# A change to a kernel

A Trainium2 kernel in Tile. Each change is traced through the code before it is run; then its result is given, and at the end why.

## The inputs

From the reference program:

~~~python
D_MODEL = 2048
BATCH = 1
SEQ = 256
DEPTH = 2
N_MIXERS = 2
N_FOX = (DEPTH + 1) // 2
N_SWA = DEPTH // 2
Q_BLOCK = 128
FOX_HEADS = 16
FOX_HEAD_DIM = D_MODEL // FOX_HEADS
FOX_WIDTH = FOX_HEADS * FOX_HEAD_DIM
SWA_HEAD_DIM = 64
SWA_Q_HEADS = D_MODEL // SWA_HEAD_DIM
SWA_KV_HEADS = SWA_Q_HEADS // 8
SWA_GROUP = SWA_Q_HEADS // SWA_KV_HEADS
SWA_WINDOW = 128
ROPE_THETA = 500000.0
ROPE_DIM = SWA_HEAD_DIM // 4
D_FF = 5632
CONV_WIDTH = 3
DEEPNORM_ALPHA = (2.0 * DEPTH) ** 0.25
DEEPNORM_BETA = (8.0 * DEPTH) ** -0.25
LN_EPS = 1e-5
ADA_SCALE = 0.2
MAX_POS_OFFSET = 4096
kernel_name = "hybrid_fox_swa_sink_convffn_deepnorm_adaln"
_drawn_inputs = setup_inputs
def setup_inputs(seed: int = 0) -> dict:
    key = jax.random.key(seed)
    ks = jax.random.split(key, 20)
    f32 = jnp.float32
    n = lambda k, shape, s: (jax.random.normal(k, shape, f32) * s)
    D = D_MODEL
    x = n(ks[0], (BATCH, SEQ, D), 1.0)
    c = n(ks[1], (BATCH, D), 1.0)
    offset = jax.random.randint(ks[2], (BATCH, 1), 0, MAX_POS_OFFSET, dtype=jnp.int32)
    positions = (offset + jnp.arange(SEQ, dtype=jnp.int32)[None, :]).astype(jnp.int32)
    fox_w_in = n(ks[3], (N_FOX, D, 3 * FOX_WIDTH + FOX_HEADS), D ** -0.5)
    fox_b_f = n(ks[4], (N_FOX, FOX_HEADS), 0.1)
    fox_w_o = n(ks[5], (N_FOX, FOX_WIDTH, D), FOX_WIDTH ** -0.5 * DEEPNORM_BETA)
    swa_w_in = n(ks[6], (N_SWA, D, (SWA_Q_HEADS + 2 * SWA_KV_HEADS) * SWA_HEAD_DIM), D ** -0.5)
    swa_sinks = n(ks[7], (N_SWA, SWA_Q_HEADS), 0.5)
    swa_w_o = n(ks[8], (N_SWA, SWA_Q_HEADS * SWA_HEAD_DIM, D), (SWA_Q_HEADS * SWA_HEAD_DIM) ** -0.5 * DEEPNORM_BETA)
    ada_w = n(ks[9], (DEPTH, D, 6 * D), ADA_SCALE * D ** -0.5)
    ada_b = n(ks[10], (DEPTH, 6 * D), 0.02)
    ffn_w_up = n(ks[11], (DEPTH, D, 2 * D_FF), D ** -0.5)
    ffn_conv_w = n(ks[12], (DEPTH, CONV_WIDTH, 2 * D_FF), CONV_WIDTH ** -0.5)
    ffn_conv_b = n(ks[13], (DEPTH, 2 * D_FF), 0.02)
    ffn_w_down = n(ks[14], (DEPTH, D_FF, D), D_FF ** -0.5 * DEEPNORM_BETA)
    ln_mix_g = 1.0 + n(ks[15], (DEPTH, D), 0.02)
    ln_mix_b = n(ks[16], (DEPTH, D), 0.02)
    ln_ffn_g = 1.0 + n(ks[17], (DEPTH, D), 0.02)
    ln_ffn_b = n(ks[18], (DEPTH, D), 0.02)
    return {"x": x, "c": c, "positions": positions,
            "fox_w_in": fox_w_in, "fox_b_f": fox_b_f, "fox_w_o": fox_w_o,
            "swa_w_in": swa_w_in, "swa_sinks": swa_sinks, "swa_w_o": swa_w_o,
            "ada_w": ada_w, "ada_b": ada_b,
            "ffn_w_up": ffn_w_up, "ffn_conv_w": ffn_conv_w, "ffn_conv_b": ffn_conv_b, "ffn_w_down": ffn_w_down,
            "ln_mix_g": ln_mix_g, "ln_mix_b": ln_mix_b, "ln_ffn_g": ln_ffn_g, "ln_ffn_b": ln_ffn_b}
def setup_inputs(seed=0):
    import zlib
    import numpy as np
    out = dict(_drawn_inputs(seed))
    spreads = {}
    factors = {'fox_b_f': 6.275, 'swa_sinks': 8.0, 'ada_b': 2.834, 'ffn_conv_b': 6.378}
    for name, (base, spread) in spreads.items():
        noise = np.random.default_rng([zlib.crc32(name.encode()), seed]).standard_normal(out[name].shape)
        drawn = base * np.exp(spread * noise) if base else spread * noise
        out[name] = __import__('jax').numpy.asarray(drawn.astype(out[name].dtype))
    for name, factor in factors.items():
        out[name] = (out[name] * factor).astype(out[name].dtype)
    return out
~~~

## The kernel

This version passes the check below. Parts that the changes do not touch are left out, as marked.

~~~python
import math
from contextlib import ExitStack
import numpy as np
import concourse.bass as bass
import concourse.tile as tile
from concourse import mybir
from concourse._compat import with_exitstack
F32 = mybir.dt.float32
F32R = mybir.dt.float32r
I32 = mybir.dt.int32
AF = mybir.ActivationFunctionType
ALU = mybir.AluOpType
AX = mybir.AxisListType
P = 128
D = 2048
S = 256
NT = S // P
KC = D // P
DEPTH = 2
FH = 16
FW = 2048
SQ = 32
SKV = 4
SG = SQ // SKV
DH2 = 64
DFF = 5632
CW = 3
ALPHA = (2.0 * DEPTH) ** 0.25
EPS = 1e-5
ROPE_DIM = 16
ROPE_THETA = 500000.0
NEG = -1.0e30
WB = 512
UK = 4
@with_exitstack
def hybrid_trunk(ctx: ExitStack, tc: tile.TileContext, a: dict, out: bass.AP):
    nc = tc.nc
    if []:
        ctx.enter_context(tc.manual_schedule(engines={getattr(mybir.EngineType, e) for e in []}))
    f32 = lambda t: t.bitcast(F32)
    cst = ctx.enter_context(tc.tile_pool(name="cst", bufs=1))
    wp = ctx.enter_context(tc.tile_pool(name="wp", bufs=10))
    hl = ctx.enter_context(tc.tile_pool(name="hl", bufs=4))
    gp = ctx.enter_context(tc.tile_pool(name="gp", bufs=24))
    tp = ctx.enter_context(tc.tile_pool(name="tp", bufs=4))
    sp = ctx.enter_context(tc.tile_pool(name="sp", bufs=4))
    psp = ctx.enter_context(tc.tile_pool(name="psp", bufs=8, space=bass.MemoryType.PSUM))
    def wtile(name="w"):
        return wp.tile([P, 2, WB], F32, tag="w", name=name)
    def gtile(name="g"):
        return gp.tile([P, 2, S], F32R, tag="g", name=name)
    def ttile(name="t"):
        return tp.tile([P, 2 * S], F32, tag="t", name=name)
    def bank(name="sm"):
        return psp.tile([P, 512], F32, tag="ps", name=name)
    def w_banks():
        return [bank("ws").rearrange("p (a s) -> p a s", a=2) for _ in range(2)]
    def x_banks():
        return [bank("xs") for _ in range(NT)]
    def mm(o, lhsT, rhs, start=False, stop=False, **kw):
        return nc.tensor.matmul(o, lhsT, rhs, start=start, stop=stop, **kw)
    def pin(ins, on=True):
        if on:
            tc.keep_in_program_order(ins)
    def split(h, l, src):
        nc.scalar.copy(h, src)
        nc.vector.tensor_tensor(l, src, f32(h), op=ALU.subtract)
    def split_v(h, l, src):
        nc.vector.tensor_copy(h, src)
        nc.vector.tensor_tensor(l, src, f32(h), op=ALU.subtract)
    rows0 = ttile("rows0").rearrange("p (a b) -> p a b", b=P)
    NADA = 6 * KC
# ... lines 73 to 75 left out
    ident = cst.tile([P, P], F32, name="ident")
# ... lines 77 to 79 left out
    ones = cst.tile([P, P], F32, name="ones")
    nc.gpsimd.memset(ones, 1.0)
    mask = cst.tile([P, 3, P], F32, name="mask")
# ... lines 83 to 87 left out
    sel = cst.tile([P, 2, FH], F32, name="sel")
# ... lines 89 to 93 left out
    x = cst.tile([P, NT, D], F32, name="x")
    csil = cst.tile([KC, P], F32, name="csil")
    nc.scalar.activation(csil, rows0[:KC, 0, :], AF.Silu)
    cact = cst.tile([P, KC], F32, name="cact")
# ... lines 98 to 100 left out
    acol = cst.tile([P, DEPTH, NADA], F32, name="acol")
# ... lines 102 to 104 left out
    NF = 2 * DFF // P
    HR = ROPE_DIM // 2
    lcol = cst.tile([P, 4, DEPTH, KC], F32, name="lcol")
    ccol = cst.tile([P, DEPTH, CW + 1, NF], F32, name="ccol")
    sink = cst.tile([P, SQ], F32, name="sink")
    nsink = cst.tile([P, SQ], F32, name="nsink")
    sint = cst.tile([P, NT, HR], F32, name="sint")
    cost = cst.tile([P, NT, HR], F32, name="cost")
    def columns():
        r = ttile("rows").rearrange("p (a b) -> p a b", b=P)
        for l in range(1, DEPTH):
            nc.gpsimd.dma_start(r[:NADA, l, :], adab[l])
        for q, nm in enumerate(("ln_mix_g", "ln_mix_b", "ln_ffn_g", "ln_ffn_b")):
            nc.gpsimd.dma_start(r[q * 32:(q + 1) * 32, 0, :], a[nm].rearrange("l (r p) -> (l r) p", p=P))
        yield
        for l in range(1, DEPTH):
            pt = bank()
            nc.tensor.transpose(pt[:, :NADA], r[:NADA, l, :], ident[:NADA, :NADA])
            yield
            nc.vector.tensor_copy(acol[:, l, :], pt[:, :NADA])
        pt = bank()
        nc.tensor.transpose(pt[:, :P], r[:, 0, :], ident)
        yield
        nc.vector.tensor_copy(lcol.rearrange("p a b c -> p (a b c)"), pt[:, :P])
        for l in range(DEPTH):
            r = ttile("rows").rearrange("p (a b) -> p a b", b=P)
            for j in range(CW):
                nc.gpsimd.dma_start(r[:NF, j, :], a["ffn_conv_w"][l, j].rearrange("(r p) -> r p", p=P))
            nc.gpsimd.dma_start(r[:NF, CW, :], a["ffn_conv_b"][l].rearrange("(r p) -> r p", p=P))
            yield
            pt = bank()
            for j in range(CW + 1):
                nc.tensor.transpose(pt[:, j * NF:(j + 1) * NF], r[:NF, j, :], ident[:NF, :NF])
            yield
            nc.vector.tensor_copy(ccol[:, l].rearrange("p a b -> p (a b)"), pt[:, :(CW + 1) * NF])
    def rotary():
        nc.gpsimd.dma_start(sink, a["swa_sinks"][0].partition_broadcast(P))
        posr = cst.tile([NT, P], I32, name="posr")
        nc.gpsimd.dma_start(posr, a["positions"].rearrange("b (t p) -> (b t) p", p=P))
        yield
        nc.vector.tensor_scalar_mul(nsink, sink, -1.0)
        posf = cst.tile([NT, P], F32, name="posf")
        nc.vector.tensor_copy(posf, posr)
        yield
        pt = bank()
        nc.tensor.transpose(pt[:, :NT], posf, ident[:NT, :NT])
        yield
        posc = cst.tile([P, NT], F32, name="posc")
        nc.vector.tensor_copy(posc, pt[:, :NT])
        inv = [float(np.float32(ROPE_THETA ** (-2.0 * i / ROPE_DIM))) for i in range(HR)]
        ang = cst.tile([P, NT, HR], F32, name="ang")
        for i in range(HR):
            nc.vector.tensor_scalar_mul(ang[:, :, i], posc, inv[i])
        nturn = cst.tile([P, NT, HR], F32, name="nturn")
        nint = cst.tile([P, NT, HR], I32, name="nint")
        nc.vector.tensor_scalar_mul(nturn, ang, 1.0 / (2.0 * math.pi))
        nc.vector.tensor_copy(nint, nturn)
        nc.vector.tensor_copy(nturn, nint)
        c1 = 6.28125
        c2 = float(np.float32(np.floor((2 * math.pi - c1) * 2 ** 21) / 2 ** 21))
        c3 = 2 * math.pi - c1 - c2
        for cc in (c1, c2, c3):
            nc.vector.scalar_tensor_tensor(ang, nturn, -cc, ang, op0=ALU.mult, op1=ALU.add)
        PI = float(np.nextafter(np.float32(math.pi), np.float32(0)))
        nc.vector.tensor_scalar(ang, ang, PI, -PI, op0=ALU.min, op1=ALU.max)
        nc.vector.scalar_tensor_tensor(nturn, ang, -1.0, ang, op0=ALU.mult, op1=ALU.max)
        nc.vector.tensor_scalar(nturn, nturn, -1.0, 0.5 * math.pi, op0=ALU.mult, op1=ALU.add)
        yield
        nc.scalar.activation(sint, ang, AF.Sin)
        nc.scalar.activation(cost, nturn, AF.Sin)
    feeds, post, work = [], [], []
    def then(fn):
        work.append(fn)
        if len(work) == 1 and not ahead[0]:
            settle()
    ahead = [0]
    def settle(left=0):
        while work and (ahead[0] > left or not left):
            f = work.pop(0)
            rest(f, *work)
            f()
    def rest(*items):
        n = 0
        for f in items:
            if f in residuals:
                residuals[f]()
                n += 1
            elif f in weights:
                n += 1
            if n > 2 - (items[0] not in weights):
                return
    residuals, weights = {}, set()
    def defer(gen):
        post.append(gen)
    def run_post():
        for g in list(post):
            if next(g, post) is post:
                post.remove(g)
    def flush():
        while post:
            run_post()
    def stream(wsrc, row0, col, ks, use):
        for kc in ks[::2]:
            r0 = (row0 + kc) * P
            w = wtile()
            pin(nc.sync.dma_start(w, wsrc[r0:r0 + 2 * P, col:col + WB].rearrange("(k p) f -> p k f", p=P)), False)
            h = hl.tile([P, 2, WB], F32R, tag="wh", name="wh")
            l = hl.tile([P, 2, WB], F32R, tag="wl", name="wl")
            pin(nc.scalar.copy(h, w), False)
            def go(kc=kc, h=h, l=l):
                ahead[0] -= 1
                run_post()
                use(kc, h, l)
                if feeds:
                    feeds.pop(0)()
                tick()
            def residual_(w=w, h=h, l=l, go=go):
                pin(nc.vector.tensor_tensor(l, w, f32(h), op=ALU.subtract), False)
                del residuals[go]
            ahead[0] += 1
            weights.add(go)
            residuals[go] = residual_
            work.append(go)
            settle(2)
    def x_mm(ps, kc, h, l, stat, last, first=0, ts=range(NT)):
        for t in ts:
            for i in range(2):
                xh, xl = stat(kc + i, t)
                mm(ps[t], xh, h[:, i, :], start=kc + i == first)
                mm(ps[t], xh, l[:, i, :])
                mm(ps[t], xl, h[:, i, :], stop=kc + i == last)
    def x_mm_end(ps, stat, nk, n):
        kept = []
        def use(kc, h, l):
            end = kc >= nk - 2 * n
            x_mm(ps, kc, h, l, stat, nk - 1, ts=(0,) if end else range(NT))
            if end:
                kept.append((kc, h, l))
            if kc + 2 >= nk:
                for e in kept:
                    x_mm(ps, *e, stat, nk - 1, ts=(1,))
        return use
    def w_mm(ps, kc, h, l, last=KC - 1, first=0):
        for i in range(2):
            for f in range(4):
                o = ps[f // 2][:, f % 2, :]
                wh, wl = h[:, i, f * P:(f + 1) * P], l[:, i, f * P:(f + 1) * P]
                mm(o, wh, hH[:, kc + i, :], start=kc + i == first and f % 2 == 0, skip_group_check=True)
                mm(o, wh, hL[:, kc + i, :], skip_group_check=True)
                mm(o, wl, hH[:, kc + i, :], stop=kc + i == last, skip_group_check=True)
    def x_stationary(wsrc, col, k0, nk, stat, end=0):
        ps = x_banks()
        use = x_mm_end(ps, stat, nk, end) if end else lambda kc, h, l: x_mm(ps, kc, h, l, stat, nk - 1)
        stream(wsrc, k0, col, list(range(nk)), use)
        return ps
    def w_stationary(wsrc, col):
        ps = w_banks()
        stream(wsrc, 0, col, list(range(KC)), lambda kc, h, l: w_mm(ps, kc, h, l))
        return ps
    bg = {"wait": [], "run": [], "n": 0, "at": 0, "gap": 1}
    def later(gens, lag=1):
        bg["wait"].extend((g, lag) for g in gens)
    def step():
        bg["n"] += 1
        for e in list(bg["run"]):
            e[1] += 1
            if e[1] % e[2] == 0 and next(e[0], bg) is bg:
                bg["run"].remove(e)
        if bg["wait"] and bg["n"] >= bg["at"]:
            g, lag = bg["wait"].pop(0)
            bg["at"] = bg["n"] + bg["gap"]
            if next(g, bg) is not bg:
                bg["run"].append([g, 0, lag])
    def drain():
        while bg["wait"] or bg["run"]:
            step()
    def tick():
        ada_tick()
        if not feeds:
            step()
# ... lines 285 to 288 left out
    held = []
    HELD = {(0,4):False,(1,4):False}
    def ada_vector(l, v):
        row = v % 3 == 2
        if (l, v) in HELD and HELD[l, v]:
            q = [cst.tile([P, 512], F32, tag=f"ha{i}", name="ha") for i in range(4)]
            part = lambda c, n: q[c // 512][:, c % 512:c % 512 + n]
            step_ = 512
        else:
            acc = cst.tile([P, D], F32, tag="acc", name="acc")
# ... lines 299 to 315 left out
        if row:
# ... lines 317 to 319 left out
            g = cst.tile([P, D], F32, tag="gate", name="gate")
# ... lines 321 to 327 left out
        ps = []
        def sums():
            ps.append(bank())
            for k in range(KC):
                pin(mm(ps[0][:, k:k + 1], part(k * P, P), ones[:, 0:1], start=True, stop=True))
        def finish():
            cv = cst.tile([P, KC], F32, tag=f"cv{v}", name="cv")
            pin(nc.vector.scalar_tensor_tensor(cv, ps[0][:, :KC], 1.0 if v % 3 else 0.0,
                                               acol[:, l, v * KC:(v + 1) * KC], op0=ALU.add, op1=ALU.add), True)
            cols[l, v] = cv
# ... lines 338 to 346 left out
    def release():
        for s_, _ in held:
            s_()
        for _, f_ in held:
            f_()
        held.clear()
        ada["held"] = False
    def ada_step():
        if ada["gen"] is None:
            if not ada_list or ada.get("held"):
                return
            ada["gen"] = ada_vector(*ada_list.pop(0))
        if next(ada["gen"], ada) is ada:
            ada["gen"] = None
    def ada_tick():
        ada["debt"] += ada["rate"]
        while ada["debt"] >= 1.0:
            ada["debt"] -= 1.0
            ada_step()
    def ada_need(l, v):
        while (l, v) not in cols and (l, v) not in gates and (l, v) not in ready_cols:
            ada_step()
    hH = cst.tile([P, KC, S], F32R, name="hH")
    hL = cst.tile([P, KC, S], F32R, name="hL")
    cst.tile([P, 24], F32, name="gap")
    def mod_turn(k, n=1):
        ps = [bank() for _ in range(n)]
        os = []
        for j in range(2):
            o = ps[j % n][:, j // n * S:(j // n + 1) * S]
            for t in range(NT):
                nc.tensor.transpose(o[:, t * P:(t + 1) * P], x[:, t, (k + j) * P:(k + j + 1) * P], ident)
            os.append(o)
        return os
    def mod_pair(G, B, k, ps, fast=False):
        tmp = ttile()
        if fast:
            for j in range(2):
                o = tmp[:, j * S:(j + 1) * S]
                g, b = G[:, k + j:k + j + 1], B[:, k + j:k + j + 1]
                nc.scalar.activation(hH[:, k + j, :], ps[j], AF.Identity, bias=b, scale=g)
                nc.vector.tensor_scalar(o, ps[j], g, b, op0=ALU.mult, op1=ALU.add)
                nc.vector.tensor_tensor(hL[:, k + j, :], o, f32(hH[:, k + j, :]), op=ALU.subtract)
            return
        nc.scalar.activation(tmp[:, :S], ps[0], AF.Identity, bias=B[:, k:k + 1], scale=G[:, k:k + 1])
        nc.vector.tensor_scalar(tmp[:, S:], ps[1], G[:, k + 1:k + 2], B[:, k + 1:k + 2],
                                op0=ALU.mult, op1=ALU.add)
        split(hH[:, k:k + 2, :], hL[:, k:k + 2, :], tmp.rearrange("p (j s) -> p j s", j=2))
    def hstat(kc, t):
        return hH[:, kc, t * P:(t + 1) * P], hL[:, kc, t * P:(t + 1) * P]
    def modulate(G, B, norm):
        def feed(k):
            if k % 4 == 0:
                norm(k // 4)
            mod_pair(G, B, k, mod_turn(k, 2), k < 4)
        feeds.extend([lambda k=k: feed(k) for k in range(0, KC, 2)])
        for _ in range(2):
            feeds.pop(0)()
    def opening(plan, proj):
        CB = 2 * P
        QK = 1024 // CB
        for v in range(2):
            cols[0, v] = cst.tile([P, KC], F32, tag=f"cv{v}", name="cv")
        def sums(cb, v, acc, ps):
            for kq in range(0, KC, QK):
                w = wp.tile([P, QK, CB], F32, tag="w", name="wo")
                nc.sync.dma_start(w, a["ada_w"][0, kq * P:(kq + QK) * P, v * D + cb * CB:v * D + (cb + 1) * CB]
                                  .rearrange("(k p) f -> p k f", p=P))
                for k in range(QK):
                    kc = kq + k
                    if kc % 8 >= 8 - 1:
                        for j in range(2):
                            c = 2 * v + j
                            mm(ps[:, c:c + 1], w[:, k, j * P:(j + 1) * P], cact[:, kc:kc + 1],
                               start=c == 0 and kc == 8 - 1, skip_group_check=True)
                    elif kc < 2:
                        nc.vector.tensor_scalar_mul(acc[:, v, k % 2, :], w[:, k, :], cact[:, kc:kc + 1])
                    else:
                        nc.vector.scalar_tensor_tensor(acc[:, v, k % 2, :], w[:, k, :], cact[:, kc:kc + 1],
                                                       acc[:, v, k % 2, :], op0=ALU.mult, op1=ALU.add)
                yield
        accs = cst.tile([P, D], F32, tag="acc", name="oacc").rearrange("p (c v q f) -> p c v q f", c=2, v=2, q=2)
        for cb, items in enumerate(plan):
            k = 2 * cb
            todo = [(*it, part) for it in items for part in range(3)]
            n = len(todo)
            if cb == D // CB:
                for it in todo:
                    proj(*it)
                break
            acc = accs[:, cb % 2]
            ps = bank("cps")
            steps = [g for v in range(2) for g in [sums(cb, v, acc, ps)] * (KC // QK)]
            for i, g in enumerate(steps):
                if i == 0 and cb % 2 == 0:
                    c = slice(cb * CB, (cb + 2) * CB)
                    nc.sync.dma_start(x[:, :, c], a["x"][0][:, c].rearrange("(t p) d -> p t d", p=P))
                next(g)
                while todo and n - len(todo) < (i + 1) * n // len(steps):
                    proj(*todo.pop(0))
            for c in range(4):
                for q in range(2):
                    mm(ps[:, c:c + 1], acc[:, c // 2, q, c % 2 * P:(c % 2 + 1) * P], ones[:, 0:1],
                       stop=q == 1, skip_group_check=True)
            tps = mod_turn(k)
            for v in range(2):
                nc.vector.scalar_tensor_tensor(cols[0, v][:, k:k + 2], ps[:, 2 * v:2 * v + 2], float(v),
                                               acol[:, 0, v * KC + k:v * KC + k + 2], op0=ALU.add, op1=ALU.add)
            mod_pair(cols[0, 1], cols[0, 0], k, tps)
    stats = cst.tile([P, NT, D // 512, nc.vector.BN_STATS_DIM], F32, name="stats")
    mhalf = cst.tile([P, 1], F32, name="mhalf")
    nc.gpsimd.memset(mhalf, -0.5)
    moments = [None] * NT
    def residual(ps, d, gate, last):
        for t in range(NT):
            tmp = ttile()
            nc.vector.tensor_tensor(tmp, ps[t], gate[:, d * 512:(d + 1) * 512], op=ALU.mult)
            xs = x[:, t, d * 512:(d + 1) * 512]
            nc.vector.tensor_tensor(xs, xs, tmp, op=ALU.add)
            if last:
                nc.vector.bn_stats(stats[:, t, d, :], xs)
                if d == D // 512 - 1:
                    mv = sp.tile([P, 2], F32, tag="mv", name="mv")
                    nc.vector.bn_aggr(mv, stats[:, t].rearrange("p a b -> p (a b)"))
                    rs = sp.tile([P, 2], F32, tag="rs", name="rs")
# ... lines 472 to 478 left out
    def normalise(d):
        for t in range(NT):
            mu, rs, nm = moments[t]
            xs = x[:, t, d * 512:(d + 1) * 512]
            if t == 0:
                nc.scalar.activation(xs, xs, AF.Identity, scale=rs, bias=nm)
            else:
                nc.vector.tensor_scalar(xs, xs, mu, rs, op0=ALU.subtract, op1=ALU.mult)
    def ln_rows(name, l):
        gb, bb = [], []
        for c in range(0, D, D // 2):
            for b, nm in ((gb, "_g"), (bb, "_b")):
                w = wtile("ln")
                nc.sync.dma_start(w.rearrange("p a f -> p (a f)"), a[name + nm][l, c:c + D // 2].partition_broadcast(P))
                b += [w[:, 0, :], w[:, 1, :]]
        return gb, bb
    def affine(name, l):
        gb, bb = ln_rows(name, l)
        yield
        for d in range(D // 512):
            c = slice(d * 512, (d + 1) * 512)
            for t in range(NT):
                pin(nc.vector.scalar_tensor_tensor(x[:, t, c], x[:, t, c], ALPHA, gb[d], op0=ALU.mult, op1=ALU.mult))
                pin(nc.vector.scalar_tensor_tensor(x[:, t, c], bb[d], ALPHA, x[:, t, c], op0=ALU.mult, op1=ALU.add))
                yield
    def scaled():
        for d in range(D // 512):
            nc.scalar.mul(x[:, :, d * 512:(d + 1) * 512], x[:, :, d * 512:(d + 1) * 512], ALPHA)
            yield
    def merged(l, v, lng, lnb, ll):
        sh, sc = cols[l, v], cols[l, v + 1]
        G = sp.tile([P, KC], F32, tag="G", name="G")
        B = sp.tile([P, KC], F32, tag="B", name="B")
        nc.vector.tensor_tensor(G, sc, lcol[:, lng, ll, :], op=ALU.mult)
        nc.vector.tensor_tensor(B, sc, lcol[:, lnb, ll, :], op=ALU.mult)
        nc.vector.tensor_tensor(B, B, sh, op=ALU.add)
        return G, B
    def probs(S_ps, skc=None, nskc=None):
        regs = ((0, P), (P, 3 * P))
        nm = sp.tile([P, 2], F32, tag="nm", name="nm")
        pr = f32(gtile("pr")).rearrange("p a b -> p (a b)")[:, :3 * P]
        ss = sp.tile([P, 2], F32, tag="ss", name="ss")
# ... lines 521 to 528 left out
        if skc is not None:
            es = sp.tile([P, 2], F32, tag="es", name="es")
# ... lines 531 to 536 left out
    def attend(scores, o_halves, rr, v, sinks=()):
        sps = bank("S")
        scores(sps)
        yield
        pr = probs(sps, *sinks)
        yield
        tps = bank("T")
        for b in range(3):
            nc.tensor.transpose(tps[:, b * P:(b + 1) * P], pr[:, b * P:(b + 1) * P], ident)
        pT = f32(gtile("pT")).rearrange("p a b -> p (a b)")[:, :3 * P]
        nc.scalar.copy(pT, tps[:, :3 * P])
        yield
        ops = bank("o")
        for b, (d0, s0, s1) in enumerate(((0, 0, 2 * P), (P, 2 * P, 3 * P))):
            mm(ops[:, d0:S], v(b), pT[:, s0:s1], start=b == 0, stop=b == 1, skip_group_check=True)
        oh, ol = o_halves()
        split(oh, ol, ops[rr, :S])
    def o_tile(kc):
        if kc >= KC - 4:
            return hH[:, kc, :], hL[:, kc, :]
        g = gtile("oT")
        return g[:, 0, :], g[:, 1, :]
    def out_proj(oT, full, w_o, l):
        def stat(kc, t):
            while kc not in full:
                step()
            return oT[kc][0][:, t * P:(t + 1) * P], oT[kc][1][:, t * P:(t + 1) * P]
        ps = {d: x_banks() for d in range(2)}
        def part(d, ks):
            use = x_mm_end(ps[d], stat, KC, 2) if d == D // WB - 1 else                 lambda kc, h, l_: x_mm(ps[d], kc, h, l_, stat, KC - 1)
            stream(w_o, 0, d * WB, ks, use)
        for i, ks in enumerate((range(0, 8), range(8, 12))):
            then(lambda i=i: ada.update(rate=((1.4,1.4,1.8,1.8), (0.9,)*4)[l][i]))
            for d in range(2):
                part(d, list(ks))
        then(lambda: ada_need(l, 2))
        for d in range(D // WB):
            if d < 2:
                part(d, list(range(12, KC)))
            else:
                then(lambda d=d: ada.update(rate=((1.4,1.4,1.8,1.8), (0.9,)*4)[l][d]))
                ps[d] = x_banks()
                part(d, list(range(KC)))
            then(lambda d=d: defer(residual(ps[d], d, gates[l, 2], True)))
        then(lambda: (flush(), ada.update(gate_free=True)))
    def fox(l, j):
        w_in, w_o = a["fox_w_in"][j], a["fox_w_o"][j]
        scale = float(P) ** -0.5
        A0, Bm = cst.tile([P, S], F32, name="A0"), gtile("Bm")[:, 0, :]
        bfc = cst.tile([P, 1], F32, name="bfc")
        nc.gpsimd.memset(bfc, 0.0)
        for b in range(4):
            nc.sync.dma_start(bfc[32 * b:32 * b + FH, :], a["fox_b_f"][j:j + 1].rearrange("l h -> h l"))
        wf = wp.tile([P, KC, FH], F32, tag="w", name="wf")
        nc.sync.dma_start(wf, w_in[:, 3 * FW:3 * FW + FH].rearrange("(k p) f -> p k f", p=P))
        fh, fl = ([gtile(n).rearrange("p a b -> p (a b)").rearrange("p (k f) -> p k f", f=P) for _ in range(4)]
                  for n in ("fh", "fl"))
        for q in range(4):
            nc.gpsimd.memset(f32(fh[q]), 0.0)
            nc.gpsimd.memset(f32(fl[q]), 0.0)
            src = wf[:, q * 4:(q + 1) * 4, :]
            for b in range(4):
                bs = slice(32 * b, 32 * b + FH)
                split_v(fh[q][:, :, bs], fl[q][:, :, bs], src)
        def forget():
            lg = bank("lg")
            for kc in range(KC):
                wh, wl = fh[kc // 4][:, kc % 4, :], fl[kc // 4][:, kc % 4, :]
                mm(lg[:, :S], wh, hH[:, kc, :], start=kc == 0)
                mm(lg[:, :S], wh, hL[:, kc, :])
                mm(lg[:, :S], wl, hH[:, kc, :], stop=kc == KC - 1)
            yield
            ze, cc = ttile("ze"), ttile("cc")
            z, e, cum = ze[:, :S], ze[:, S:], cc[:, :S]
            nc.vector.tensor_scalar_add(z, lg[:, :S], bfc)
            nc.vector.scalar_tensor_tensor(e, z, -1.0, z, op0=ALU.mult, op1=ALU.max)
            nc.scalar.activation(e, e, AF.Exp, scale=-1.0)
            nc.scalar.activation(e, e, AF.Ln, bias=1.0)
            yield
            nc.vector.scalar_tensor_tensor(z, z, 0.0, e, op0=ALU.min, op1=ALU.subtract)
            nc.gpsimd.memset(e, 1.0)
            nc.vector.tensor_tensor_scan(cum, e, z, 0.0, op0=ALU.mult, op1=ALU.add)
            cH = gtile("cH")[:, 0, :]
            nc.vector.tensor_copy(cH, cum)
            nc.vector.tensor_tensor(z, cum, f32(cH), op=ALU.subtract)
            nc.gpsimd.memset(A0, 0.0)
            nc.gpsimd.memset(f32(Bm), 1.0)
            nc.vector.tensor_copy(A0[64:64 + FH, :], f32(cH)[64:64 + FH, :])
            nc.vector.tensor_copy(A0[96:96 + FH, :], z[96:96 + FH, :])
            nc.vector.tensor_scalar_mul(Bm[0:FH, :], f32(cH)[0:FH, :], -1.0)
            nc.vector.tensor_scalar_mul(Bm[32:32 + FH, :], z[32:32 + FH, :], -1.0)
            ready.append(True)
        ready = []
        oT, full = {}, set()
        def evac_v(ps, V, then, old):
            for t in range(NT):
                v = f32(gtile("v")).rearrange("p a b -> p (a b)")
                if old:
                    nc.vector.tensor_tensor(v, ps[t], old[t], op=ALU.add)
                else:
                    nc.scalar.copy(v, ps[t])
                V.append(v)
                yield
            later(then, 2)
        def evac_qk(ps, part, qk, old):
            for b in range(2):
                src = ps[b]
                if old:
                    src = ttile("sum").rearrange("p (a s) -> p a s", a=2)
                    nc.vector.tensor_tensor(src, ps[b], old[b].rearrange("p (a s) -> p a s", a=2), op=ALU.add)
                th, tl = gtile("qh"), gtile("ql")
                if part == 0:
                    nc.scalar.mul(th, src, scale)
                    nc.vector.scalar_tensor_tensor(tl, src, scale, f32(th), op0=ALU.mult, op1=ALU.subtract)
                else:
                    split(th, tl, src)
                qk.append((th, tl))
                yield
        def head(blk, hh, q, k, V):
            h = blk * 4 + hh
            assert ready
            qh, ql = (i[:, hh % 2, :] for i in q[hh // 2])
            kh, kl = (i[:, hh % 2, :] for i in k[hh // 2])
            A = gtile("A")[:, 0, :]
            if True:
                nc.scalar.activation(A, A0, AF.Identity, scale=sel[:, 0, h:h + 1], bias=sel[:, 1, h:h + 1])
            else:
                nc.vector.tensor_scalar(A, A0, sel[:, 0, h:h + 1], sel[:, 1, h:h + 1],
                                        op0=ALU.mult, op1=ALU.add)
            yield
            def scores(sps):
                for r in range(2):
                    o = sps[:, r * P:(r + 1) * P + r * P]
                    qs = slice(r * P, (r + 1) * P)
                    ks = slice(0, (r + 1) * P)
                    mm(o, A[:, qs], Bm[:, ks], start=True, skip_group_check=True)
                    mm(o, qh[:, qs], kh[:, ks], skip_group_check=True)
                    mm(o, qh[:, qs], kl[:, ks], skip_group_check=True)
                    mm(o, ql[:, qs], kh[:, ks], stop=True, skip_group_check=True)
            def o_halves():
                oT[h] = o_tile(h)
                full.add(h)
                return oT[h]
            hs = slice(hh * P, (hh + 1) * P)
            yield from attend(scores, o_halves, slice(0, P), lambda b: V[b][:, hs])
        TC = KC // 2
        plan = [[], [(0, 0)], [(0, 1)], [(0, 2)], [(0, 3), (1, 0)], [(1, 1), (1, 2)], [(1, 3), (1, 4)], [(1, 5), (1, 6)], [(1, 7)]]
        done, banks, old = {}, {}, {}
        last = {}
        for items in plan:
            for blk, k2 in items:
                last[blk] = 2 * k2 + 1
        def first_block(blk, k2, part):
            if part == 0 and blk not in banks:
                def change():
                    for b, ps in banks.items():
                        if b not in old:
                            old[b] = []
                            for i, p in enumerate(ps):
                                g = [f32(gtile("part")).rearrange("p a b -> p (a b)") for _ in range(2)]
                                for gi, pi in zip(g, p):
                                    nc.scalar.copy(gi, pi if i == 2 else pi.rearrange("p a s -> p (a s)"))
                                old[b].append(g)
                    banks[blk] = w_banks(), w_banks(), x_banks()
                then(change)
            k = 2 * k2
            def use(kc, h, l):
                if part < 2:
                    w_mm(banks[blk][part], kc, h, l, last[blk])
                else:
                    x_mm(banks[blk][part], kc, h, l, hstat, last[blk])
            stream(w_in, 0, part * FW + blk * WB, [k, k + 1], use)
            done[blk] = k + 2
        opening(plan, first_block)
        settle()
        later([forget(), columns(), rotary(), scaled()])
        for blk, rate in zip((1,0,2,3), (.9,1.1,1.2,1.4)):
            then(lambda rate=rate: ada.update(rate=rate))
            q, k, V = [], [], []
            n = done.get(blk, 0)
            def more(part, banks_, mul):
                if n == KC:
                    return banks[blk][part]
                ps = banks_()
                stream(w_in, 0, part * FW + blk * WB, list(range(n, KC)), lambda kc, h, l: mul(ps, kc, h, l, n))
                return ps
            o = old.get(blk, [None] * 3)
            wm = lambda ps, kc, h, l, n: w_mm(ps, kc, h, l, first=n)
            pq = more(0, w_banks, wm)
            then(lambda ps=pq, q=q, o=o: defer(evac_qk(ps, 0, q, o[0])))
            pk = more(1, w_banks, wm)
            then(lambda ps=pk, k=k, o=o: defer(evac_qk(ps, 1, k, o[1])))
            pv = more(2, x_banks, lambda ps, kc, h, l, n: x_mm(ps, kc, h, l, hstat, KC - 1, first=n))
            then(lambda ps=pv, V=V, o=o, hs=[head(blk, hh, q, k, V) for hh in range(4)]: defer(evac_v(ps, V, hs, o[2])))
        out_proj(oT, full, w_o, l)
    def rope(t, buf, nh):
        t1, t2, t3 = (tp.tile([P, SG, HR], F32, tag=n, bufs=1, name=n)[:, :nh, :] for n in ("r1", "r2", "r3"))
        a1, a2 = buf[:, :, 0:HR], buf[:, :, HR:2 * HR]
        cs = cost[:, t:t + 1, :].broadcast_to([P, nh, HR])
        sn = sint[:, t:t + 1, :].broadcast_to([P, nh, HR])
        nc.vector.tensor_tensor(t1, a1, sn, op=ALU.mult)
        nc.vector.tensor_tensor(t2, a2, sn, op=ALU.mult)
        nc.vector.tensor_tensor(t3, a1, cs, op=ALU.mult)
        nc.vector.tensor_tensor(a2, a2, cs, op=ALU.mult)
        nc.vector.tensor_tensor(a1, t3, t2, op=ALU.subtract)
        nc.vector.tensor_tensor(a2, a2, t1, op=ALU.add)
    def swa(l, j):
        w_in, w_o = a["swa_w_in"][j], a["swa_w_o"][j]
        KOFF = SQ * DH2
        kT = [[gtile("kT") for _ in range(SKV // 2)] for _ in range(2)]
        Vg = wtile("V")
        V = [Vg[:, t, :(SKV + 2) * DH2] for t in range(NT)]
# ... lines 749 to 802 left out
            def scores(sps):
                for r in range(2):
                    o = sps[:, r * P:(r + 1) * P + r * P]
                    qs = slice(r * P, (r + 1) * P)
                    ks = slice(0, (r + 1) * P)
                    mm(o, q[:, qs], kh[:, ks], start=True, skip_group_check=True)
                    mm(o, q[:, qs], kl[:, ks], stop=True, skip_group_check=True)
            def o_halves():
                kc = h // 2
                if e % 2 == 0:
                    oT[kc] = o_tile(kc)
                else:
                    full.add(kc)
                return oT[kc][0][rr, :], oT[kc][1][rr, :]
            yield from attend(scores, o_halves, rr, lambda b: V[b][:, (g + 1 - e % 2) * DH2:(g + 3 - e % 2) * DH2],
                              (sink[:, h:h + 1], nsink[:, h:h + 1]))
        ps = x_stationary(w_in, KOFF, 0, KC, hstat)
# ... lines 820 to 826 left out
    def conv_ffn(l):
        w_up, w_dn = a["ffn_w_up"][l], a["ffn_w_down"][l]
        NB = DFF // WB
        cw = lambda j, f: ccol[:, l, j, f:f + 1]
        def conv(pf, f):
            u = tp.tile([P, S], F32, tag="u", bufs=3, name="u")
            nc.scalar.activation(u, pf, AF.Identity, bias=cw(CW, f), scale=cw(2, f))
            nc.vector.scalar_tensor_tensor(u[:, 1:], pf[:, :S - 1], cw(1, f), u[:, 1:],
                                           op0=ALU.mult, op1=ALU.add)
            nc.vector.scalar_tensor_tensor(u[:, 2:], pf[:, :S - 2], cw(0, f), u[:, 2:],
                                           op0=ALU.mult, op1=ALU.add)
            return u
        def evac(ps, f0, then):
            u = None
            for f in range(5):
                v = conv(ps[f // 2][:, f % 2, :], f0 + f) if f < 4 else None
                if u is not None:
                    then(f - 1, u)
                u = v
                yield
                yield
        def silu(sil):
            def f_(f, u):
                nc.scalar.activation(sil[f // 2][:, (f % 2) * S:(f % 2 + 1) * S], u, AF.Silu)
            return f_
        def gated(sil, gT):
            def f_(f, u):
                nc.vector.tensor_tensor(u, u, sil[f // 2][:, (f % 2) * S:(f % 2 + 1) * S], op=ALU.mult)
                g = gtile("gT")
                split(g[:, 0, :], g[:, 1, :], u)
                gT.append(g)
            return f_
# ... lines 859 to 868 left out
            def stat(kc, t, gT=gT):
                while kc >= len(gT):
                    run_post()
                return gT[kc][:, 0, t * P:(t + 1) * P], gT[kc][:, 1, t * P:(t + 1) * P]
            def ready(si=si):
                if si == 0:
                    drain()
                ada_need(l, 5)
                ada["rate"] = (0.6, 0.4)[l]
# ... lines 878 to 882 left out
    def between(l, v, g, b, name, ll):
        ada_need(l, v)
        ada_need(l, v + 1)
        release()
        modulate(*merged(l, v, g, b, ll), normalise)
        later([affine(name, ll)])
# ... lines 889 to 894 left out
        then(lambda l=l: between(l, 3, 0, 1, "ln_mix", l))
# ... lines 896 to 899 left out
    for t in range(NT):
        mu, rs, _ = moments[t]
        for d in range(D // 512):
            c = slice(d * 512, (d + 1) * 512)
            nc.vector.scalar_tensor_tensor(x[:, t, c], x[:, t, c], mu, gb[d], op0=ALU.subtract, op1=ALU.mult)
            nc.vector.scalar_tensor_tensor(x[:, t, c], x[:, t, c], rs, bb[d], op0=ALU.mult, op1=ALU.add)
            nc.sync.dma_start(ov[:, t, c], x[:, t, c])
_INS = ["x", "c", "positions", "fox_w_in", "fox_b_f", "fox_w_o", "swa_w_in", "swa_sinks", "swa_w_o",
        "ada_w", "ada_b", "ffn_w_up", "ffn_conv_w", "ffn_conv_b", "ffn_w_down",
        "ln_mix_g", "ln_mix_b", "ln_ffn_g", "ln_ffn_b"]
def kernel(**inputs):
    import numpy as _np
    import concourse.bacc as _bacc
    import concourse.tile as _tile
    from concourse import mybir as _mybir
    from concourse.bass_utils import run_bass_kernel_spmd as _run
    nc = _bacc.Bacc("TRN2", target_bir_lowering=False, num_devices=1)
    arrays, args = {}, {}
    for name in _INS:
        v = _np.ascontiguousarray(inputs[name])
        arrays[f"in_{name}_dram"] = v
        args[name] = nc.dram_tensor(f"in_{name}_dram", v.shape, _mybir.dt.from_np(v.dtype),
                                    kind="ExternalInput").ap()
    out = nc.dram_tensor("out_0_dram", (1, S, D), F32, kind="ExternalOutput").ap()
    with _tile.TileContext(nc) as tc:
        hybrid_trunk(tc, args, out)
    r = _run(nc, [arrays], core_ids=[0])
    return r.results[0]["out_0_dram"]
~~~

## The check

Each version is built for the chip and then run in the instruction-level simulator with its race detector on. The run must end, and the outputs must be finite and agree with the reference within bounds. A version can fail by a data race, a semaphore race, a deadlock, NaN or inf, wrong values, a read of memory that it has not written, or a refusal by the build. The simulator fills memory that was never written with NaN and refuses most reads of bytes that still belong to an earlier tile. Tile gives a tile its slot at its first write; tiles of one tag take their slots in the order in which the code first writes them, while other ready work may be reordered; a deadlock over slots is found when the kernel is built. The race detector takes semaphore waits and drains, with what follows from them, as order. Queue order serves between TensorE's matmuls and transposes, except in the row-tile case below; on another engine it does not order a compute instruction's write after an earlier compute instruction's read, whatever the distance. It also counts as data races, when nothing orders them, two engines on one PSUM bank and 32-partition quadrant, reads included; two matmuls from different row tiles of one tiling mode into one bank and quadrant; and two Pool instructions in which different Q7 cores both read or both write the same 16 partitions, the cores being counted from each operand's start partition. A wait on an engine's compute instruction covers its earlier compute instructions. Most reads of SBUF or PSUM bytes last written under another tensor's name are refused, padding included.

## Change 1, to the kernel above

~~~diff
--- before.py
+++ after.py
@@ -41,7 +41,7 @@
     cst = ctx.enter_context(tc.tile_pool(name="cst", bufs=1))
     wp = ctx.enter_context(tc.tile_pool(name="wp", bufs=10))
     hl = ctx.enter_context(tc.tile_pool(name="hl", bufs=4))
-    gp = ctx.enter_context(tc.tile_pool(name="gp", bufs=24))
+    gp = ctx.enter_context(tc.tile_pool(name="gp", bufs=31))
     tp = ctx.enter_context(tc.tile_pool(name="tp", bufs=4))
     sp = ctx.enter_context(tc.tile_pool(name="sp", bufs=4))
     psp = ctx.enter_context(tc.tile_pool(name="psp", bufs=8, space=bass.MemoryType.PSUM))
@@ -402,23 +402,24 @@
         feeds.extend([lambda k=k: feed(k) for k in range(0, KC, 2)])
         for _ in range(2):
             feeds.pop(0)()
-    def opening(plan, proj):
+    def opening(plan, proj, also):
         CB = 2 * P
         QK = 1024 // CB
         for v in range(2):
             cols[0, v] = cst.tile([P, KC], F32, tag=f"cv{v}", name="cv")
         def sums(cb, v, acc, ps):
+            pe = 8 - (3 if cb == 0 else 1)
             for kq in range(0, KC, QK):
                 w = wp.tile([P, QK, CB], F32, tag="w", name="wo")
                 nc.sync.dma_start(w, a["ada_w"][0, kq * P:(kq + QK) * P, v * D + cb * CB:v * D + (cb + 1) * CB]
                                   .rearrange("(k p) f -> p k f", p=P))
                 for k in range(QK):
                     kc = kq + k
-                    if kc % 8 >= 8 - 1:
+                    if kc % 8 >= pe:
                         for j in range(2):
                             c = 2 * v + j
                             mm(ps[:, c:c + 1], w[:, k, j * P:(j + 1) * P], cact[:, kc:kc + 1],
-                               start=c == 0 and kc == 8 - 1, skip_group_check=True)
+                               start=c == 0 and kc == pe, skip_group_check=True)
                     elif kc < 2:
                         nc.vector.tensor_scalar_mul(acc[:, v, k % 2, :], w[:, k, :], cact[:, kc:kc + 1])
                     else:
@@ -436,6 +437,7 @@
                 break
             acc = accs[:, cb % 2]
             ps = bank("cps")
+            also.get(cb, lambda: None)()
             steps = [g for v in range(2) for g in [sums(cb, v, acc, ps)] * (KC // QK)]
             for i, g in enumerate(steps):
                 if i == 0 and cb % 2 == 0:
@@ -584,24 +586,28 @@
         scale = float(P) ** -0.5
         A0, Bm = cst.tile([P, S], F32, name="A0"), gtile("Bm")[:, 0, :]
         bfc = cst.tile([P, 1], F32, name="bfc")
+        wf = cst.tile([P, KC, FH], F32, name="wf")
         nc.gpsimd.memset(bfc, 0.0)
-        for b in range(4):
-            nc.sync.dma_start(bfc[32 * b:32 * b + FH, :], a["fox_b_f"][j:j + 1].rearrange("l h -> h l"))
-        wf = wp.tile([P, KC, FH], F32, tag="w", name="wf")
-        nc.sync.dma_start(wf, w_in[:, 3 * FW:3 * FW + FH].rearrange("(k p) f -> p k f", p=P))
-        fh, fl = ([gtile(n).rearrange("p a b -> p (a b)").rearrange("p (k f) -> p k f", f=P) for _ in range(4)]
-                  for n in ("fh", "fl"))
-        for q in range(4):
-            nc.gpsimd.memset(f32(fh[q]), 0.0)
-            nc.gpsimd.memset(f32(fl[q]), 0.0)
-            src = wf[:, q * 4:(q + 1) * 4, :]
+        def forget_load():
             for b in range(4):
-                bs = slice(32 * b, 32 * b + FH)
-                split_v(fh[q][:, :, bs], fl[q][:, :, bs], src)
+                nc.sync.dma_start(bfc[32 * b:32 * b + FH, :], a["fox_b_f"][j:j + 1].rearrange("l h -> h l"))
+            nc.sync.dma_start(wf, w_in[:, 3 * FW:3 * FW + FH].rearrange("(k p) f -> p k f", p=P))
+        fh, fl = [], []
+        def forget_split():
+            KH = KC // 2
+            for q in range(2):
+                src = wf[:, q * KH:(q + 1) * KH, :].unsqueeze(2).broadcast_to([P, KH, P // FH, FH])
+                h = hl.tile([P, 2, WB], F32R, tag="wh", name="fh")
+                l = hl.tile([P, 2, WB], F32R, tag="wl", name="fl")
+                ho, lo = (i.rearrange("p a (k r f) -> p (a k) r f", r=P // FH, f=FH) for i in (h, l))
+                nc.scalar.copy(ho, src)
+                nc.vector.tensor_tensor(lo, src, f32(ho), op=ALU.subtract)
+                fh.append(h.rearrange("p a (k f) -> p (a k) f", f=P))
+                fl.append(l.rearrange("p a (k f) -> p (a k) f", f=P))
         def forget():
             lg = bank("lg")
             for kc in range(KC):
-                wh, wl = fh[kc // 4][:, kc % 4, :], fl[kc // 4][:, kc % 4, :]
+                wh, wl = fh[kc // 8][:, kc % 8, :], fl[kc // 8][:, kc % 8, :]
                 mm(lg[:, :S], wh, hH[:, kc, :], start=kc == 0)
                 mm(lg[:, :S], wh, hL[:, kc, :])
                 mm(lg[:, :S], wl, hH[:, kc, :], stop=kc == KC - 1)
@@ -629,21 +635,24 @@
         ready = []
         oT, full = {}, set()
         def evac_v(ps, V, then, old):
+            ps = ps()
             for t in range(NT):
-                v = f32(gtile("v")).rearrange("p a b -> p (a b)")
                 if old:
-                    nc.vector.tensor_tensor(v, ps[t], old[t], op=ALU.add)
+                    v = f32(old[t])
+                    nc.vector.tensor_tensor(v, ps[t], v, op=ALU.add)
                 else:
+                    v = f32(gtile("v")).rearrange("p a b -> p (a b)")
                     nc.scalar.copy(v, ps[t])
                 V.append(v)
                 yield
             later(then, 2)
         def evac_qk(ps, part, qk, old):
+            ps = ps()
             for b in range(2):
                 src = ps[b]
                 if old:
-                    src = ttile("sum").rearrange("p (a s) -> p a s", a=2)
-                    nc.vector.tensor_tensor(src, ps[b], old[b].rearrange("p (a s) -> p a s", a=2), op=ALU.add)
+                    src = f32(old[b]).rearrange("p (a s) -> p a s", a=2)
+                    nc.vector.tensor_tensor(src, ps[b], src, op=ALU.add)
                 th, tl = gtile("qh"), gtile("ql")
                 if part == 0:
                     nc.scalar.mul(th, src, scale)
@@ -680,47 +689,44 @@
             hs = slice(hh * P, (hh + 1) * P)
             yield from attend(scores, o_halves, slice(0, P), lambda b: V[b][:, hs])
         TC = KC // 2
-        plan = [[], [(0, 0)], [(0, 1)], [(0, 2)], [(0, 3), (1, 0)], [(1, 1), (1, 2)], [(1, 3), (1, 4)], [(1, 5), (1, 6)], [(1, 7)]]
-        done, banks, old = {}, {}, {}
-        last = {}
-        for items in plan:
-            for blk, k2 in items:
-                last[blk] = 2 * k2 + 1
+        plan = [[], [(3, 0), (2, 0)], [(2, 1), (1, 0)], [(1, 1), (1, 2)], [(1, 3), (0, 0)],
+                [(0, 1), (0, 2)], [(0, 3), (0, 4)], [(0, 5), (0, 6)], [(0, 7)]]
+        done, banks, old, first = {}, {}, {}, {}
+        items = [it for step_ in plan for it in step_]
+        until = {it: nxt is not None and nxt[0] != it[0] for it, nxt in zip(items, items[1:] + [None])}
         def first_block(blk, k2, part):
-            if part == 0 and blk not in banks:
-                def change():
-                    for b, ps in banks.items():
-                        if b not in old:
-                            old[b] = []
-                            for i, p in enumerate(ps):
-                                g = [f32(gtile("part")).rearrange("p a b -> p (a b)") for _ in range(2)]
-                                for gi, pi in zip(g, p):
-                                    nc.scalar.copy(gi, pi if i == 2 else pi.rearrange("p a s -> p (a s)"))
-                                old[b].append(g)
-                    banks[blk] = w_banks(), w_banks(), x_banks()
-                then(change)
             k = 2 * k2
             def use(kc, h, l):
-                if part < 2:
-                    w_mm(banks[blk][part], kc, h, l, last[blk])
-                else:
-                    x_mm(banks[blk][part], kc, h, l, hstat, last[blk])
+                if (blk, part) not in banks:
+                    banks[blk, part] = x_banks() if part == 2 else w_banks()
+                    first[blk, part] = k
+                ps, leaves = banks[blk, part], until[blk, k2]
+                args = (kc, h, l) if part < 2 else (kc, h, l, hstat)
+                (w_mm if part < 2 else x_mm)(ps, *args, k + 1 if leaves else KC - 1, first=first[blk, part])
+                if leaves:
+                    old[blk, part] = []
+                    for p in ps:
+                        g = gtile("part").rearrange("p a b -> p (a b)")
+                        nc.scalar.copy(f32(g), p if part == 2 else p.rearrange("p a s -> p (a s)"))
+                        old[blk, part].append(g)
+                    del banks[blk, part]
             stream(w_in, 0, part * FW + blk * WB, [k, k + 1], use)
             done[blk] = k + 2
-        opening(plan, first_block)
+        opening(plan, first_block, {6: forget_load})
         settle()
+        forget_split()
         later([forget(), columns(), rotary(), scaled()])
-        for blk, rate in zip((1,0,2,3), (.9,1.1,1.2,1.4)):
+        for blk, rate in zip(range(4), (1.0, 1.3, 1.5, 1.6)):
             then(lambda rate=rate: ada.update(rate=rate))
             q, k, V = [], [], []
             n = done.get(blk, 0)
-            def more(part, banks_, mul):
+            def more(part, banks_, mul, blk=blk, n=n):
                 if n == KC:
-                    return banks[blk][part]
+                    return lambda: banks[blk, part]
                 ps = banks_()
                 stream(w_in, 0, part * FW + blk * WB, list(range(n, KC)), lambda kc, h, l: mul(ps, kc, h, l, n))
-                return ps
-            o = old.get(blk, [None] * 3)
+                return lambda: ps
+            o = [old.get((blk, part)) for part in range(3)]
             wm = lambda ps, kc, h, l, n: w_mm(ps, kc, h, l, first=n)
             pq = more(0, w_banks, wm)
             then(lambda ps=pq, q=q, o=o: defer(evac_qk(ps, 0, q, o[0])))
@@ -913,7 +919,7 @@
     import concourse.tile as _tile
     from concourse import mybir as _mybir
     from concourse.bass_utils import run_bass_kernel_spmd as _run
-    nc = _bacc.Bacc("TRN2", target_bir_lowering=False, num_devices=1)
+    nc = _bacc.Bacc("TRN2", target_bir_lowering=False, num_devices=1, dynamic_dma_scratch_size=1024)
     arrays, args = {}, {}
     for name in _INS:
         v = _np.ascontiguousarray(inputs[name])
~~~

### Trace

1. The diff, hunk by hunk.
 - `gp` grows from 24 to 31 slots of tag "g". Each slot is [P, 2, 256] at 4 bytes, or 2 KiB per partition.
 - `opening` takes `also`. `pe` is 5 for cb 0 and 7 elsewhere, and moves matmuls in the "cps" bank.
 - `also.get(cb, ...)()` runs `forget_load` at cb 6.
 - `wf` moves from tag "w" to `cst`. `fh`/`fl` move from eight "g" tiles to two "wh" and two "wl" tiles of `hl`.
 - `forget` indexes `fh[kc // 8][:, kc % 8, :]`.
 - `evac_v` and `evac_qk` take a callable `ps` and sum into the `old` tiles in place.
 - `plan` now starts blocks 3, 2 and 1 and finishes block 0. Each abandoned (blk, part) is copied into "part" tiles of tag "g".
 - The blocks run in the order 0, 1, 2, 3, and `more` binds `blk` and `n`.
 - `dynamic_dma_scratch_size=1024` is passed to the builder.

2. Space. Growth is 7 × 2048 = 14336 B for `gp` and 16 × 16 × 4 = 1024 B for `wf`, 15360 B together. The Trainium skill's SBUF page gives a 16 KiB descriptor scratch per partition. If the new argument is that scratch in bytes, 16384 − 1024 = 15360 B are freed, exactly the growth. The full total is not formed here.

3. Does `pe = 5` lose a product or a start? For cb 0, kc 5, 6, 7 and 13, 14, 15 go to the PE. kc 0 and 1 initialise both `acc` halves, and kc 2–4 and 8–12 add to them. The start falls at c == 0, kc == 5, which is the bank's first matmul since v = 0 comes first. For the other cb, kc 7 and 15 go to the PE, as before. Columns 1–3 then find clear bits and overwrite. This closes.

4. Is `wf` written before it is read? `forget_load` runs at cb 6 and its DMAs fill `wf` and 16 rows of each quadrant of `bfc`, after the memset. `forget_split` reads `wf` after `opening`. The broadcast source is [P, 8, 8, 16], and `ho` is the tile of 1024 elements viewed as (a k) = 8, r = 8, f = 16. The shapes match. The weights now repeat every 16 columns, so row 32b + i still holds head i. Rows 16–31 hold extra values, but `A0` and `Bm` take only rows 0–15, 32–47, 64–79 and 96–111. This closes.

5. Can the `hl` slots lock? `fh` takes two of four "wh" slots. Block 1's first two chunks take the others, and the third chunk waits for `forget`'s matmuls, which are traced in the first `go`. They need the `lg` bank: six block-0 banks and two for block 1's q fill all eight, so `lg` waits for a block-0 evacuation. That evacuation is traced after the third copy, but `pin(..., False)` leaves the stream unpinned, so ready work may overtake it. No cycle follows from this alone.

6. How many "part" tiles are there? The item order is (3,0), (2,0), (2,1), (1,0) … (1,3), (0,0) … (0,7). `until` is True for (3,0), (2,1) and (1,3). Each leaving block has three parts of two banks, and a bank of 512 words fits one `gtile`. That makes 3 × 6 = 18 "g" tiles, all held until their block's evacuation. Before the change a single block left, with 6 tiles.

7. The "g" order after the opening. `done[0]` is 16, so block 0 streams nothing and its three evacuations are deferred at once. `done[1]` is 8, so each block-1 part has four chunks. Let go1 … go4 be the q chunks and go5 the first k chunk. A `go` calls `run_post`, then `use`, then `tick`.
 - go1 and go2: each writes q 2, k 2 and v 1. Live: 18 + 10 = 28. `old` is empty for block 0.
 - go3: `forget`'s third section writes `cH` and `Bm`. `cH` can be freed there, and `Bm` stays for every head. Live: 29. `evac_v` finishes here and queues heads 0–3.
 - The steps start `forget` at go1, `columns` at go2, `rotary` at go3, `scaled` at go4, head 0 at go5 and head 1 at go6.
 - go5: block 1's `evac_qk` for b = 0 writes `th` and `tl`. Live: 31. Its `old` tile is freed after `tl`, giving 30. Head 0 then writes `A`, giving 31.
 - go6: `evac_qk` for b = 1 writes `th`, and all 31 slots are taken.

8. Does a slot come free for that `th`? Head 0's scores, traced at go7, read `A` and need no new "g" tile, only a bank. That releases `A`, and `th` takes the slot. Live again: 17 parts, `Bm`, block 0's ten, block 1's first pair, and this `th`, so 17 + 1 + 10 + 2 + 1 = 31.

9. Does a slot come free for the next tile, this pair's `tl`?
 - Its own `old[b]` is read by the `tl` instruction itself, so it cannot go first.
 - Block 1's k parts go only after later `th`/`tl` tiles. Its V parts are summed in place and become V, freeing nothing.
 - The parts of blocks 2 and 3 are read far later.
 - Block 0's first q and k pair serves heads 0 and 1. Head 1 must first write its `A`, which the code writes after this `tl`. The second pair needs heads 2 and 3, whose `A` come later still.
 - Block 0's V needs `pT`, and head 0's `pr` already follows `tl`.
 - `Bm` serves all sixteen heads.
 Tiles of one tag are first written in code order, so none of these later tiles can overtake `tl`. The wait closes on itself.

10. Could the count be off by one? `cH` is already excluded, `A` is already released, and the first summed `old` tile is already subtracted. The old code at the same point held 6 parts, 10 block tiles and `Bm`, 17 of 24 with `fh`/`fl` gone. The new code holds 29 of 31. Two net for q and two net for k must still arrive before head 1 can free a pair. Lines of `ada_vector`, `probs` and `residual` are partly left out; a "g" tile there could only add to the count.

11. Remaining places. `more` returns lambdas bound to `ps` or to `blk`, and `banks[0, part]` still exists because block 0 never leaves. The in-place sums have identical shapes. Starts come from `first[blk, part]`, and the leave-stop is k + 1, the last row of that pair. These close.

12. Forecast. The fault met first is the slot cycle on tag "g", at the low half of block 1's second q pair. It follows from counts on the printed lines and does not depend on schedule, and the build should report it. The scratch and space question is a lesser, open risk.

Verdict before the run: it deadlocks (chance of passing: 9 in 100).

### Result

The version deadlocked.

~~~text
DeadlockException: Deadlock detected!
Tile ql_2294 (needed by I-2296, InstTensorScalarPtr from kernel.py::659) is waiting for a slot of tag 'g' of pool 'gp' (bufs=31); all of that tag's slots are held by Bm_132, part_1023, part_1068, part_1070, part_1096, part_1098, part_292, part_294, part_341, part_343, part_371, part_373, part_544, part_546, part_591, part_593, part_619, part_621, qh_1998, qh_2002, qh_2093, qh_2097, qh_2244, qh_2293, ql_1999, ql_2003, ql_2094, ql_2098, ql_2245, v_2006, v_2101.
Tile wh_2559 (needed by I-2561, InstTensorCopy from kernel.py::213) is waiting for a slot of tag 'wh' (without tag= or offset=, a tile's tag is its name) of pool 'hl' (bufs=4); all of that tag's slots are held by wh_2358, wh_2414, wh_2463, wh_2509.
Tile wa_2662 (needed by I-2663, InstDMACopy from kernel.py::307) is waiting for a slot of tag 'w' of pool 'wp' (bufs=10); all of that tag's slots are held by w_2557, w_2594, w_2631, wa_2321, wa_2389, wa_2484, wa_2530, wa_2533, wa_2575, wa_2612.
If the tiles on a line above must be live at the same time, raise bufs= for their tag or give some of them another tag.
  line 930, in kernel: with _tile.TileContext(nc) as tc:
~~~

## Trying a fix

Step 9 of the trace found this fault. The message's `ql_2294` is its `tl`; the 31 holders are 17 `part`, `Bm_132`, block 0's ten and block 1's `qh_2244`, `ql_2245`, `qh_2293`. Head 1's `A` would need another slot next. The `wh` and `w` lines follow.

~~~diff
--- before.py
+++ after.py
@@ -654,5 +654,6 @@
                     src = f32(old[b]).rearrange("p (a s) -> p a s", a=2)
                     nc.vector.tensor_tensor(src, ps[b], src, op=ALU.add)
-                th, tl = gtile("qh"), gtile("ql")
+                th = gtile("qh")
+                tl = old[b].rearrange("p (a s) -> p a s", a=2) if old else gtile("ql")
                 if part == 0:
                     nc.scalar.mul(th, src, scale)
@@ -667,5 +668,5 @@
             qh, ql = (i[:, hh % 2, :] for i in q[hh // 2])
             kh, kl = (i[:, hh % 2, :] for i in k[hh // 2])
-            A = gtile("A")[:, 0, :]
+            A = tp.tile([P, 2 * S], F32R, tag="t", name="A")[:, :S]
             if True:
                 nc.scalar.activation(A, A0, AF.Identity, scale=sel[:, 0, h:h + 1], bias=sel[:, 1, h:h + 1])
~~~

With `tl` written over the summed part, block 1's q pairs raise 29 live tiles to 31, exactly `bufs=31`. `A` no longer needs a "g" slot, so heads 0 and 1 can release block 0's first q and k pairs before the k evacuation. Space is unchanged. Tag "t" has four slots: one `rows` and two live `A` make three, and `sum` is gone. Left-out users of "t" and faults hidden until now remain the risk. Chance of passing: 77 in 100.

The patched version was refused by the build.

~~~text
DOES NOT COMPILE: [INTERNAL_ERROR] [NCC_INLA001] Unhandled exception with message: === BIR verification failed ===
Reason: Instruction output is consumed by FP32r matmult I-2848 but is not rounded to FP32r
Instruction: I-1069
Opcode: TensorCopy
Instruction Source: (TensorCopy: I-1069)Source Kernel "kernel:"File "kernel.py",line 711
Output index: 0
Argument AP:
Access Pattern: [[512,128],[1,512]]
Offset: 0
Memory Location: {part_1068}@SB<0,186880>(128x2048)#Internal DebugInfo: <part_1068||[128, 2, 256]>
[cut]
~~~

### A second try, on top of the first

The first try's cause holds: the slot deadlock is gone. Its patch brought a new fault, a low half kept in a `part` tile. The message, cut after its trace, names `part_1068`, written at line 711 by `nc.scalar.copy(f32(g), ...)`. That is a plain fp32 copy. The try then made this tile the `tl` of block 1, an FP32r matmul operand, and the build wants every such writer rounded. The in-place sum into `f32(old[b])` is the same slip. Rounding the partial sums would lose their low bits, so `tl` needs its own "g" tile, within 31. Summing into a "t" tile, as before the change, ends `old[b]` before the pair. The first q pair then goes 29, 28, 30 and the second 30, 29, 31. `evac_v` may stay in place, since its `V` feeds fp32 matmuls.

~~~diff
--- before.py
+++ after.py
@@ -652,8 +652,7 @@
                 src = ps[b]
                 if old:
-                    src = f32(old[b]).rearrange("p (a s) -> p a s", a=2)
-                    nc.vector.tensor_tensor(src, ps[b], src, op=ALU.add)
-                th = gtile("qh")
-                tl = old[b].rearrange("p (a s) -> p a s", a=2) if old else gtile("ql")
+                    src = ttile("sum").rearrange("p (a s) -> p a s", a=2)
+                    nc.vector.tensor_tensor(src, ps[b], f32(old[b]).rearrange("p (a s) -> p a s", a=2), op=ALU.add)
+                th, tl = gtile("qh"), gtile("ql")
                 if part == 0:
                     nc.scalar.mul(th, src, scale)
~~~

The `part` tiles now feed no FP32r matmul, while `th`, `tl` and `A` are all written as F32R. The "g" peak is 31 of 31 at block 1's second q pair, after which heads 0 and 1 release four tiles. Tag "t" holds at most `rows`, two `A` and one `sum`, four of four. Space does not grow. A left-out "t" user, or a fault after the refused build step, remains the risk. Chance of passing: 80 in 100.

The patched version passed the check.

The run confirms that moving `A` and the sums to tag "t" cures the cycle with `bufs=31`; it was not run on a chip. Given up are the in-place q and k sums, and four "t" slots now serve `A` too, beside `sum`, `rows`, `ze`, `cc` and the `tmp` tiles. "wants every such writer rounded" is too wide: `nc.gpsimd.memset(f32(Bm), 1.0)` feeds FP32r matmuls and built. "The `wh` and `w` lines follow" leans on left-out line 307. The count for "t" is not proven against left-out lines.

## Why change 1 failed

In Tile, tiles of one tag are first written in code order. So a wait for a slot closes on itself once each reader that would free one depends on the waiting tile or on a later tile of that tag. Before the change only one block left, with 6 parked tiles, and 17 of 24 slots were held before the next block's q pairs, against 29 of 31 after it.

The first try met a second rule, stated by the build's verifier: a plain fp32 copy may not write a tile that an FP32r matmul consumes. The change's own `part` tiles fed no matmul of that kind.

On a chip. The build stops while the instructions are being ordered, so no program exists and nothing reaches a chip.

The trace in hindsight. Steps 6 to 9 decided it, and step 9 named the waiting tile. One side claim is false. Step 10: "two net for k must still arrive before head 1 can free a pair". By step 7's own counting, head 1 starts at go6 and, with lag 2, issues its scores at go8; block 1's k is evacuated from go9, so only q's tiles precede. The cycle does not need the claim. Step 10's doubt about left-out "g" tiles is settled for this point by the message's list, which holds none. The space doubt of step 2 is settled for the check: the patched version keeps `bufs=31`, `wf` in `cst` and the scratch argument, and it passed.

To carry over. When a change parks more long-lived tiles in a tag that evacuations also write, count the tag's live tiles at each later first write in code order, and check that the last reader of some held tile needs neither the waiting tile nor a later one of that tag. Before reusing a parked tile as an FP32r matmul operand, check how each instruction that writes it, the first and any later one, writes it.
